# A change to a kernel

A Trainium2 kernel in raw Bass. Each change is traced through the code before it is run; then its result is given, and at the end why.

## The inputs

From the reference program:

~~~python
D_MODEL = 1024
BATCH = 1
SEQ = 512
DEPTH = 2
DEC_BATCH = 8
DEC_SEQ = 4
PAST_LEN = 2048
PAGE_SIZE = 128
N_EVEN = (DEPTH + 1) // 2
N_ODD = DEPTH // 2
CONV_K = 3
EPS = 1e-6
A_WIDTH = D_MODEL // 2
B_HEADS = 8
B_KV_HEADS = 2
B_GROUP = B_HEADS // B_KV_HEADS
B_HEAD_DIM = (D_MODEL // 2) // B_HEADS
WINDOW = 128
AB_SPLITS = [A_WIDTH, 2 * A_WIDTH, 3 * A_WIDTH, 3 * A_WIDTH + B_HEADS * B_HEAD_DIM,
             3 * A_WIDTH + (B_HEADS + B_KV_HEADS) * B_HEAD_DIM]
D_IN_AB = 3 * A_WIDTH + (B_HEADS + 2 * B_KV_HEADS) * B_HEAD_DIM
D_MIX_AB = A_WIDTH + B_HEADS * B_HEAD_DIM
C_HEADS = 8
C_DK = 128
C_DV = D_MODEL // C_HEADS
C_DK_T = C_HEADS * C_DK
C_DV_T = C_HEADS * C_DV
D_IN_C = 2 * C_DK_T + 2 * C_DV_T
HGRN_CHUNK = 64
D_FF = ((8 * D_MODEL // 3 + 255) // 256) * 256
kernel_name = 'hybrid_shortconv_swa_hgrn2_convffn_step'
_drawn_inputs = setup_inputs
def setup_inputs(seed: int = 0) -> dict:
    key = jax.random.key(seed)
    ks = jax.random.split(key, 24)
    f32 = jnp.float32
    def nrm(k, shape, scale=1.0):
        return scale * jax.random.normal(k, shape, f32)
    win_buf = min(WINDOW, PAST_LEN)
    return {
        'x_prompt': nrm(ks[0], (BATCH, SEQ, D_MODEL)),
        'x_sample': nrm(ks[1], (DEC_BATCH, DEC_SEQ, D_MODEL)),
        'state_conv_a': nrm(ks[2], (N_EVEN, DEC_BATCH, CONV_K - 1, A_WIDTH)),
        'cache_swa_k': nrm(ks[3], (N_EVEN, DEC_BATCH, win_buf, B_KV_HEADS, B_HEAD_DIM)),
        'cache_swa_v': nrm(ks[4], (N_EVEN, DEC_BATCH, win_buf, B_KV_HEADS, B_HEAD_DIM)),
        'state_hgrn': nrm(ks[5], (N_ODD, DEC_BATCH, C_HEADS, C_DK, C_DV), 0.3),
        'state_ffn_conv': nrm(ks[6], (DEPTH, DEC_BATCH, CONV_K - 1, D_FF), 0.5),
        'norm_mix_pre': 1.0 + nrm(ks[7], (DEPTH, D_MODEL), 0.02),
        'norm_mix_post': 1.0 + nrm(ks[8], (DEPTH, D_MODEL), 0.02),
        'norm_ffn_pre': 1.0 + nrm(ks[9], (DEPTH, D_MODEL), 0.02),
        'norm_ffn_post': 1.0 + nrm(ks[10], (DEPTH, D_MODEL), 0.02),
        'w_in_ab': nrm(ks[11], (N_EVEN, D_MODEL, D_IN_AB), D_MODEL ** -0.5),
        'conv_a_w': nrm(ks[12], (N_EVEN, CONV_K, A_WIDTH), CONV_K ** -0.5),
        'attn_sinks': nrm(ks[13], (N_EVEN, B_HEADS)),
        'w_out_ab': nrm(ks[14], (N_EVEN, D_MIX_AB, D_MODEL), D_MIX_AB ** -0.5),
        'w_in_c': nrm(ks[15], (N_ODD, D_MODEL, D_IN_C), D_MODEL ** -0.5),
        'hgrn_lb_logits': nrm(ks[16], (DEPTH, C_DK_T)),
        'hgrn_norm_g': 1.0 + nrm(ks[17], (N_ODD, C_DV), 0.02),
        'w_out_c': nrm(ks[18], (N_ODD, C_DV_T, D_MODEL), C_DV_T ** -0.5),
        'w_ffn_up': nrm(ks[19], (DEPTH, D_MODEL, 2 * D_FF), D_MODEL ** -0.5),
        'ffn_conv_w': nrm(ks[20], (DEPTH, CONV_K, D_FF), CONV_K ** -0.5),
        'w_ffn_down': nrm(ks[21], (DEPTH, D_FF, D_MODEL), D_FF ** -0.5),
    }
def setup_inputs(seed=0):
    import zlib
    import numpy as np
    out = dict(_drawn_inputs(seed))
    spreads = {}
    factors = {'norm_ffn_post': 2.914, 'hgrn_norm_g': 5.283}
    for name, (base, spread) in spreads.items():
        noise = np.random.default_rng([zlib.crc32(name.encode()), seed]).standard_normal(out[name].shape)
        drawn = base * np.exp(spread * noise) if base else spread * noise
        out[name] = __import__('jax').numpy.asarray(drawn.astype(out[name].dtype))
    for name, factor in factors.items():
        out[name] = (out[name] * factor).astype(out[name].dtype)
    return out
~~~

## The kernel

This version passes the check below. Parts that the changes do not touch are left out, as marked.

~~~python
from contextlib import ExitStack
import numpy as np
import concourse.bass as bass
from concourse import mybir
F32 = mybir.dt.float32
F32R = mybir.dt.float32r
I32 = mybir.dt.int32
ALU = mybir.AluOpType
ACT = mybir.ActivationFunctionType
AX_X = mybir.AxisListType.X
P = 128
D = 1024
TP, NB, TS = 512, 8, 4
T = TP + NB * TS
H = T // 2
KD = D // P
A_W = 512
CA = A_W // P
WIN = 128
NBLK = TP // WIN
HD = 64
GRP = 4
DFF = 2816
# ... lines 24 to 32 stand in the diff
PHASES = [("in_ab", 18, 8), ("out_ab", 8, 8), ("up0", 2 * KF, 8), ("down0", 2 * KD, KFH),
          ("in_c", 4 * HEADS, 8), ("out_c", 8, 8), ("up1", 2 * KF, 8), ("down1", 2 * KD, KFH)]
# ... lines 35 to 44 left out
V_LB = V_CONVF + 2 * 3 * KF
V_NG = V_LB + 16
V_SINK = V_NG + 1
V_SINKS = V_SINK + 8
NV = V_SINKS + 1
# ... lines 50 to 52 left out
def half_of(m):
    n, h = divmod(m, 2)
    kt = [k for name, u, k in PHASES if UNIT0[name] <= n < UNIT0[name] + u][0]
# ... lines 56 to 62 left out
def slot_of(n):
# ... lines 64 to 67 left out
        if n - UNIT0[name] in (2, 3):
            return (8, 4)[n - UNIT0[name] - 2]
# ... lines 70 to 75 stand in the diff
    def mark(self, ins):
        ins.then_inc(self.sem, 1)
# ... lines 78 to 80 left out
def shape_tables():
    slopes = np.exp2(-8.0 * np.arange(1, 9, dtype=np.float32) / 8)
    q, k = np.arange(P)[:, None], np.arange(2 * WIN)[None]
    dist = q + WIN - k
    ok = (dist >= 0) & (dist < WIN)
    bias = np.where(ok[:, None], -slopes[None, :, None] * dist[:, None], NEG).astype(np.float32)
    row = np.arange(P)
    g, j, t = row // 16 % 2, row // 4 % 4, row % 4
# ... lines 89 to 95 stand in the diff
    masks = np.stack(masks, 1).astype(np.int32)
    s, t = np.arange(NB * TS)[:, None], np.arange(NB * TS)[None]
    mask_s = ((s // TS == t // TS) & (s <= t)).astype(np.int32)
    own = (np.arange(3 * NB * TS)[:, None] % (NB * TS) // TS == np.arange(NB)[None]).astype(np.float32)
    own = np.repeat(own[:, :, None], P, 2)
    keep = np.ones((P, T), np.float32)
    keep[:, 0:TP:CH] = 0
    keep[:, TP::TS] = 0
    return {"c_ident": np.eye(P, dtype=np.float32), "c_bias": bias, "c_bias_s": bias_s,
            "c_masks": masks, "c_mask_s": mask_s, "c_own": own, "c_keep": keep}
def build(nc, dram):
    ctx = ExitStack()
    def sb(name, shape, dt=F32, at=ctx):
        return at.enter_context(nc.sbuf_tensor(name, shape, dt))
    def bank(name):
        return ctx.enter_context(nc.psum_tensor(name, [P, 512], F32))
    def sem(name):
        return ctx.enter_context(nc.semaphore(name))
    with ctx:
        x = sb("x", [P, KD, T])
        rstd = sb("rstd", [P, T])
        S = [sb(f"scratch{i}", [P, T]) for i in range(4)]
        vec = sb("vec", [P, NV])
# ... lines 119 to 122 left out
        ident = sb("ident", [P, P])
# ... lines 124 to 134 left out
        with ExitStack() as at:
# ... lines 136 to 143 left out
            with ExitStack() as a:
# ... lines 145 to 170 left out
                with ExitStack() as b:
                    Gk, G, qn, vv, gn, sg, eG, kd, qG, E1, E2 = [
# ... lines 173 to 185 stand in the diff
                    Snew = sb("Snew", [P, NB, P], F32, b)
                    vbd = sb("vbd", [3 * NB * TS, NB, P], F32R, b)
                    own = sb("own", [3 * NB * TS, NB, P], F32, b)
                    masks = sb("masks", [P, 1 + len(SPANS), CH], I32, b)
                    mask_s = sb("mask_s", [NB * TS, NB * TS], I32, b)
                    keep = sb("keep", [P, T], F32, b)
            with ExitStack() as a:
# ... lines 193 to 199 stand in the diff
        half_done = sem("half_done")
        cols_done = sem("cols_done")
# ... lines 202 to 245 left out
        C = {n: sem(n) for n in names}
# ... lines 247 to 258 left out
        def later(ap, span):
            return ap.rearrange("p (n a s) -> p n a s", a=2, s=span)[:, :, 1, :]
        R0, R1, R2 = [slice(i * NB * TS, (i + 1) * NB * TS) for i in range(3)]
# ... lines 262 to 266 left out
        block = ctx.enter_context(nc.Block())
        @block.sync
        def _(sp_q):
# ... lines 270 to 276 left out
            sp_q.dma_start(vec[:], dram["vec"]).then_inc(vec_in, 16)
            for name, units, kt_ in PHASES:
                if name == "in_ab":
                    for u in range(units):
# ... lines 281 to 283 left out
                        if u == 3:
                            sp_q.dma_start(ident[:], dram["c_ident"]).then_inc(const_in, 16)
# ... lines 286 to 316 left out
        def _(pe):
            def half(m, off, out, moving, kt_base, start, stop, tile_waits=None, ks=None, signal=1, ts=(0, 1), done=None):
# ... lines 319 to 322 left out
                for k in ks or range(kts):
# ... lines 324 to 328 left out
                    for q, (w, mv) in enumerate(passes):
                        for t in ts:
                            mm = pe.matmul(acc[out][:, t, 0:H], w[slot][:, wc], mv[:, kk_, t * H:(t + 1) * H],
# ... lines 332 to 418 left out
            def values_transposed(part):
# ... lines 420 to 423 left out
                else:
# ... lines 425 to 427 left out
                    for b in range(4):
                        c = TP + (b0 + b) * TS
                        mm = pe.transpose(A[4 - part][0:TS, b * P:(b + 1) * P], v_sb[:, c:c + TS], ident[:])
                mm.then_inc(vT_done, 1)
            def sample_scores():
# ... lines 433 to 435 left out
                for b in range(NB):
                    r = 32 * (b % 4)
                    mm = pe.matmul(A[b // 4][r:r + 32, 0:WIN + TS], qbd[:, b, :], kc[:, b, :], start=True, stop=True)
                mm.then_inc(s_done, 1)
            def sample_probs_transposed():
                pe.wait_ge(p_ready, 1)
                pe.wait_ge(vT_copied, 3)
                for c in range(2):
                    pe.transpose(A[2][:, c * P:(c + 1) * P], pr_s[:, c, 0:WIN], ident[:])
                    mm = pe.transpose(A[3][0:TS, c * P:(c + 1) * P], pr_s[:, c, WIN:WIN + TS], ident[:])
                mm.then_inc(pT_done, 1)
            def sample_out():
                pe.wait_ge(pT_copied, 2)
                for v, p, new in ((vc, pT_s, False), (vnew, pT_n, True)):
                    for b in range(NB):
                        for i in range(4):
                            rows, g = slice(32 * i, 32 * i + 32), 16 * (i // 2)
                            at, r = 32 * b + g, 32 * (b % 4) + g
                            mm = pe.matmul(A[2][rows, at:at + 16], v[:, b, rows], p[:, b // 4, r:r + 16],
                                           start=not new and b == 0, stop=new, skip_group_check=True)
                mm.then_inc(o_done, 1)
            def scores(s):
# ... lines 458 to 460 left out
                for j in range(2):
                    for g in range(2):
                        rows = slice(64 * g, 64 * g + 64)
                        mm = pe.matmul(A[g][:, j * 256 + lo_k:j * 256 + 256],
# ... lines 465 to 467 left out
            def probs_transposed(s):
# ... lines 469 to 472 left out
                for c in range(1 if s < 2 else 0, 2):
                    for j in range(GRP):
                        mm = pe.transpose(A[2 + c][:, j * P:(j + 1) * P], pr[s % 2][:, j, c * WIN:(c + 1) * WIN], ident[:])
                mm.then_inc(pT_done, 1)
            def attention_out(s):
# ... lines 478 to 480 left out
                for c in range(first, 2):
                    for g in range(2):
                        rows = slice(64 * g, 64 * g + 64)
                        mm = pe.matmul(A[2][rows, 0:256], vtok[:, n - 1 + c, rows], pT[:, c, 256 * g:256 * g + 256],
                                       start=c == first, stop=c == 1)
                mm.then_inc(o_done, 1)
# ... lines 487 to 524 left out
            def ffn(layer):
# ... lines 526 to 554 left out
                    down(i, False)
                down(KD // 2 - 1, False)
# ... lines 557 to 583 stand in the diff
                    if t == 0:
                        pe.wait_ge(C["diag_ready"], prev + 1)
                        pe.wait_ge(C["diag_exp"], 2 * prev + 2)
                        pe.wait_ge(C["kdT_copied"], prev + 1)
                        levels(prev, 0)
                        pe.wait_ge(C["v_hi"], prev + 1)
# ... lines 590 to 607 stand in the diff
                        for z in range(2):
                            pe.matmul(A[z][:, :], kt_s[:], vbd[:, 4 * z:4 * z + 4, :], start=True, stop=True
# ... lines 610 to 626 stand in the diff
                    if t == 4:
                        pe.wait_ge(C["snew_ready"], 2 * prev + 2)
                        pe.wait_ge(C["osq_ready"], prev + 1)
                        pe.matmul(A[0][:, 0:H], ones[:], S[2][:, 0:H], start=True, stop=True)
# ... lines 631 to 649 stand in the diff
                    pe.wait_ge(evac, TILE0["in_c"] + u - 1 + 4 * hd)
                    for e in range(2):
                        if prev is None and (u, e) == (2, 0):
# ... lines 653 to 676 left out
        def _(act):
            step = Steps(act_step)
            def split(m, off):
# ... lines 680 to 691 left out
                cols, to = slice(kt0 * P, (kt0 + kts) * P), half_at(slot, h_)
                act.copy(w_hi[slot][:, to:to + kts * P], raw[n % 4][:, cols]).then_inc(hi_ready, 1)
# ... lines 694 to 729 left out
            def sums_out(pre, t):
                act.wait_ge(sq_summed, 2 * pre - 1 + t)
                act.copy(S[2][:, cols(t)], A[2 + t][:, 0:H]).then_inc(sums_taken, 1)
# ... lines 733 to 775 left out
            def normalise(s):
                act.wait_ge(p_sum, 2 * s + 4)
                w = slice(WIN, 2 * WIN) if s < 2 else slice(0, 2 * WIN)
                for j in range(GRP):
                    i_ = act.activation(pr[s % 2][:, j, w], pr[s % 2][:, j, w], ACT.Copy,
# ... lines 781 to 894 left out
            def after_down(post, gain=None, name=None):
# ... lines 896 to 915 left out
                for k in range(KD):
# ... lines 917 to 922 left out
                    if k < 4:
                        to, table = ((keep, "c_keep"), (masks, "c_masks"), (mask_s, "c_mask_s"), (own, "c_own"))[k]
                        act.dma_start(to[:], dram[table]).then_inc(const_c, 16)
                    if k == 5:
                        act.dma_start(S0[:], dram["state0"][0, :, :, :]).then_inc(state0_in, 16)
# ... lines 928 to 932 left out
            def ffn(layer):
                name = f"up{layer}"
                def up(i, s_off, first=False):
                    for u in range(2):
                        pair = CA + KF * layer + u + 2 * i
                        for t in range(4):
# ... lines 939 to 953 left out
                            if t == 3:
# ... lines 955 to 958 left out
                                act.copy(g_hi[:, u + 2 * i, :], S[3][:]).then_inc(g_hi_ready, 1)
# ... lines 960 to 982 left out
            STEPS_C = 7
            def hgrn_tick(t, prev, cur):
                if prev is not None:
                    if t == 0:
                        act.wait_ge(C["gn_ready"], prev + 1)
                        step.mark(act.activation(sg[:], sg[:], ACT.Exp, scale=-1.0))
                        step.wait(act)
                        step.mark(act.activation(sg[:], sg[:], ACT.Ln, bias=1.0))
                        step.wait(act)
# ... lines 992 to 999 stand in the diff
                    if t == 4:
# ... lines 1001 to 1008 left out
                        act.dma_start(dram["o_sp"][prev, :, :], Sst[:, NCH - 1, :]).then_inc(state_out, 16)
                if cur is not None:
                    if t == 1:
# ... lines 1012 to 1014 left out
                        step.mark(act.activation(S[1][:], S[1][:], ACT.Ln, bias=1.0))
# ... lines 1016 to 1032 stand in the diff
                        act.wait_ge(C["ff_ready"], cur + 1)
                        act.activation(S[1][:], Gk[:], ACT.Ln).then_inc(C["lf_ready"], 1)
                    if t == 3:
                        act.wait_ge(C["G_ready"], cur + 1)
# ... lines 1037 to 1047 stand in the diff
                if cur is not None:
                    if t == 4:
# ... lines 1050 to 1058 stand in the diff
                    if t == 7:
                        act.wait_ge(state0_in, 16 * cur + 16)
                        act.wait_ge(C["eG_ready"], cur + 1)
                        if prev is not None:
                            act.wait_ge(state_out, 32 * prev + 32)
                        for b in range(NB):
                            last = TP + (b + 1) * TS - 1
# ... lines 1066 to 1071 stand in the diff
                        step.mark(act.copy(v_hi_s[:], A[2][R0, 0:P]))
                        step.wait(act)
                        act.copy(v3_s[R2, :], v_hi_s[:])
                        act.copy(v3_s[R0, :], v_hi_s[:]).then_inc(C["v_hi"], 1)
            def head(hd, prev, s_off):
                for t in range(8):
                    for q in halves_at(t, prev is None):
# ... lines 1079 to 1083 left out
            base = step.n
# ... lines 1085 to 1096 left out
        def _(dve):
            step = Steps(dve_step)
            def split(m, off):
# ... lines 1100 to 1105 left out
                cols, to = slice(kt0 * P, (kt0 + kts) * P), slice(half_at(slot, h_), half_at(slot, h_) + kts * P)
                dve.tensor_tensor(w_lo[slot][:, to], raw[n % 4][:, cols], w_hi[slot][:, to], ALU.subtract
                                  ).then_inc(lo_ready, 1)
            def col(c, k):
# ... lines 1110 to 1115 left out
            def conv(src, w0, w1, count, sample_count):
# ... lines 1117 to 1124 left out
                dve.scalar_tensor_tensor(ys, sp[:, :, 0:TS], w0, ys, ALU.mult, ALU.add).then_inc(conv_done, 1)
            def square_added(k):
                dve.wait_ge(sq_ready, k + 1)
                if k == 1:
                    dve.tensor_tensor(S[2][:], S[0][:], S[1][:], ALU.add).then_inc(sq_added, 2)
                else:
                    dve.wait_ge(sq_added, k)
                    dve.tensor_tensor(S[2][:], S[2][:], S[k % 2][:], ALU.add).then_inc(sq_added, 1)
# ... lines 1133 to 1319 left out
            def after_down(post, layer, u_done, name=None):
# ... lines 1321 to 1323 left out
                if pre == 4:
                    for t in range(2):
                        dve.wait_ge(rstd_ready, 2 * post + 1 + t)
                        scaled(0, t)
                        for k in range(KD):
                            at = step.n
# ... lines 1330 to 1353 left out
            def ffn(layer):
                name = f"up{layer}"
                def first_unit(t):
                    pair = CA + KF * layer
                    if t == 1:
# ... lines 1359 to 1361 left out
                        dve.tensor_tensor(S[0][:], S[0][:], rstd[:], ALU.mult).then_inc(rescaled, 1)
                        dve.wait_ge(rescaled, RESCALED[name] + 1)
                    else:
                        dve.wait_ge(gate_ready, pair + CA + 1)
                        dve.tensor_tensor(S[3][:], S[3][:], S[2][:], ALU.mult).then_inc(rescaled, 1)
                        dve.wait_ge(g_hi_ready, pair + 1)
                        dve.tensor_tensor(g_lo[:, 0, :], S[3][:], g_hi[:, 0, :], ALU.subtract).then_inc(g_ready, 1)
                def up(i, s_off, first=False):
                    for u in range(2):
# ... lines 1371 to 1373 left out
                        for t in range(4):
# ... lines 1375 to 1379 left out
                            if t == 1:
                                dve.wait_ge(half_done, 2 * UNIT0[name] + 4 * u + 2 + 8 * i)
                                dve.wait_ge(sp_ready, pair)
                                dve.tensor_tensor(tok2(S[0][:]), acc_v[0], tok2(rstd[:]), ALU.mult).then_inc(evac, 1)
                            if t == 2:
                                conv(S[0], col(w, j), col(w + KF, j), pair, pair)
                            if t == 3:
                                dve.wait_ge(half_done, 2 * UNIT0[name] + 4 * u + 4 + 8 * i)
                                dve.wait_ge(gate_ready, pair + CA + 1)
                                dve.tensor_tensor(tok2(S[3][:]), acc_v[1], tok2(S[2][:]), ALU.mult).then_inc(evac, 1)
# ... lines 1390 to 1392 left out
                base = step.n
                up(0, 0, True)
                per = step.n - base
                base = step.n
# ... lines 1397 to 1418 left out
            def level_ops(l, cur):
                v, g, gk = [z.rearrange("p (n a s) -> p n a s", a=2, s=SPANS[l]) for z in (lev[l][:], G[:, 0:TP], Gk[:, 0:TP])]
                mid = g[:, :, 0, SPANS[l] - 1:SPANS[l]].broadcast_to([P, TP // (2 * SPANS[l]), SPANS[l]])
# ... lines 1422 to 1428 stand in the diff
                dve.wait_ge(C["u_done"], prev + 1)
                step.mark(dve.tensor_copy(Sst[:, 0, :], A[0][:, 0:P]))
                for c in range(1, NCH):
# ... lines 1432 to 1438 stand in the diff
            def state_added(prev):
                dve.wait_ge(C["s0_scaled"], prev + 1)
                for z in range(2):
                    dve.wait_ge(C["us_done"], 2 * prev + 1 + z)
                    half_b = slice(4 * z, 4 * z + 4)
                    dve.tensor_tensor(Snew[:, half_b, :], Snew[:, half_b, :],
                                      A[z][:].rearrange("p (a b) -> p a b", a=4), ALU.add).then_inc(C["snew_ready"], 1)
            def kd_ops(cur):
                dve.wait_ge(C["G_ready"], cur + 1)
                step.mark(dve.tensor_tensor(Gk[:], G[:], S[0][:], ALU.add))
                step.wait(dve)
                gp, gk = [z[:, 0:TP].rearrange("p (c s) -> p c s", c=NCH) for z in (G, Gk)]
# ... lines 1451 to 1455 left out
            def diag_ops(cur):
                gs_ = sample(G[:, TP:T])
                g8 = G[:, 0:TP].rearrange("p (c s) -> p c s", s=8)
                for to, of in ((E1, G), (E2, Gk)):
                    dve.tensor_tensor(to[:, 0:TP].rearrange("p (c s) -> p c s", s=8),
                                      of[:, 0:TP].rearrange("p (c s) -> p c s", s=8),
                                      g8[:, :, 3:4].broadcast_to([P, TP // 8, 8]), ALU.subtract)
                    i_ = dve.tensor_tensor(sample(to[:, TP:T]), sample(of[:, TP:T]),
                                           gs_[:, :, 1:2].broadcast_to([P, NB, TS]), ALU.subtract)
                i_.then_inc(C["diag_diff"], 1)
            def kdT_lo(cur):
                dve.wait_ge(C["kdT_hi"], cur + 1)
                dve.tensor_tensor(kt_s[R2, :], A[1][R0, 0:P], kt_s[R0, :], ALU.subtract).then_inc(C["kdT_copied"], 1)
# ... lines 1469 to 1491 stand in the diff
                out = (S[0], qn, vv, gn)[u]
                if isinstance(cur, int) and cur == 0 and t == 1:
                    first_pair("in_c", (S[0][:], qn[:]))
                    dve.wait_ge(rstd_ready, 10)
                    dve.tensor_tensor(S[0][:], S[0][:], rstd[:], ALU.mult).then_inc(rescaled, 1)
                    dve.wait_ge(rescaled, RESCALED["in_c"] + 1)
                else:
# ... lines 1499 to 1501 left out
                    dve.tensor_tensor(tok2(out[:]), acc_v[u % 2], tok2(rstd[:]), ALU.mult).then_inc(evac, 1)
                if t == 1:
                    dve.wait_ge(evac, tile("in_c", 0) + 4 * cur)
                    dve.tensor_scalar(S[0][:], S[0][:], -80.0, None, ALU.max).then_inc(C["fl_ready"], 1)
                    if isinstance(cur, int) and cur == 0:
                        dve.tensor_tensor(qn[:], qn[:], rstd[:], ALU.mult).then_inc(rescaled, 1)
                        dve.wait_ge(rescaled, RESCALED["in_c"] + 2)
                if t == 7:
                    dve.wait_ge(evac, tile("in_c", 3) + 4 * cur)
                    dve.tensor_scalar(sg[:], gn[:], -80.0, None, ALU.max).then_inc(C["gn_ready"], 1)
            def hgrn_tick(t, prev, cur):
# ... lines 1513 to 1519 stand in the diff
                    if t == 1:
                        dve.wait_ge(C["v_lo"], prev + 1)
# ... lines 1522 to 1535 stand in the diff
                        dve.wait_ge(C["og_ready"], prev + 1)
# ... lines 1537 to 1543 stand in the diff
                if prev is not None and t == 3:
                    if cur is not None:
# ... lines 1546 to 1549 left out
                if cur is None:
                    return
                if t == 2:
# ... lines 1553 to 1562 left out
                    if prev is None:
# ... lines 1564 to 1566 left out
                    dve.tensor_tensor_scan(G[:], keep[:], S[1][:], 0.0, ALU.mult, ALU.add).then_inc(C["G_ready"], 1)
                if prev is None and t == 3:
                    kd_ops(cur)
                    diag_ops(cur)
                if t == 4:
                    level_ops(0, cur)
                    level_ops(1, cur)
# ... lines 1574 to 1590 stand in the diff
                    if t == 3 and prev is not None:
                        state_added(prev)
                    if t % 2 and not (first and t == 3):
                        head_out(t, hd)
                    if t == 7 and prev is not None:
                        dve.wait_ge(state_out, 32 * prev + 32)
                    for q in halves_at(t, prev is None):
                        if not (first and t == 1):
# ... lines 1599 to 1605 stand in the diff
            step.n = base + STEPS_C * (HEADS - 2)
            head(HEADS - 1, HEADS - 2, 8 * (HEADS - 1))
            assert step.n == base + STEPS_C * (HEADS - 1), step.n - base
# ... lines 1609 to 1613 left out
        @block.gpsimd
        def _(pool):
# ... lines 1616 to 1619 left out
            def add_squares(norm):
# ... lines 1621 to 1624 left out
                pool.tensor_tensor(S[2][:], S[0][:], S[1][:], ALU.add).then_inc(sq_added, 2)
                for t in range(2 if norm % 4 == 1 else 1):
                    q = cols(t) if norm % 4 == 1 else slice(0, T)
                    for k in range(2, KD - 1):
                        pool.wait_ge(sq_ready, SQ0[i] + 1 + k + (KD - 3) * t)
                        pool.wait_ge(sq_added, AD0[i] + k + (KD - 3) * t)
                        pool.tensor_tensor(S[2][:, q], S[2][:, q], S[k % 2][:, q], ALU.add).then_inc(sq_added, 1)
# ... lines 1632 to 1653 left out
            def normalise(s):
                pool.wait_ge(p_sum, 2 * s + 4)
                z = sm_s[:, 5, :].rearrange("p (c a) -> p c a", a=1).broadcast_to([P, 2, WIN + TS])
                pool.tensor_tensor(pr_s[:], pr_s[:], z, ALU.mult).then_inc(p_ready, 1)
            for m in range(12, 36):
                c, r = divmod(m - 12, 6)
                if r == 1:
                    pool.wait_ge(evac, tile("in_ab", 6 + 3 * c))
                    pool.tensor_tensor(S[0][:], S[0][:], rstd[:], ALU.mult).then_inc(gate_ready, 1)
                if r == 3:
                    conv_side(S[3], lambda: st_a[:, c, :, :], lambda: tail_a[:, c, :], c, tile("in_ab", 7 + 3 * c))
                if r == 4:
                    pool.wait_ge(conv_done, c + 1)
                    pool.tensor_tensor(S[1][:], S[1][:], rstd[:], ALU.mult).then_inc(gate_ready, 1)
# ... lines 1668 to 1670 left out
            def ffn(layer):
                base = step.n
                def gate(j, ready, count):
# ... lines 1674 to 1676 left out
                    pool.tensor_tensor(S[2][:], S[2][:], rstd[:], ALU.mult).then_inc(gate_ready, 1)
# ... lines 1678 to 1690 left out
            def hgrn(prev, cur):
                if prev is not None:
                    pool.wait_ge(C["sg_ready"], prev + 1)
                    pool.tensor_tensor(sg[:], sg[:], gn[:], ALU.mult).then_inc(C["gs_ready"], 1)
# ... lines 1695 to 1718 left out
def _layouts(a):
    f = {k: np.asarray(v) for k, v in a.items()}
    xt = np.concatenate([f["x_prompt"][0], f["x_sample"].reshape(NB * TS, D)], 0).T
    def units(w, cols, kt=8):
# ... lines 1723 to 1733 left out
    rows = np.concatenate([A_W + p for p in pair] + [np.arange(A_W)])
# ... lines 1735 to 1745 left out
    row = np.arange(P)
# ... lines 1747 to 1784 left out
~~~

## The check

Each version is built for the chip and then run in the instruction-level simulator with its race detector on. The run must end, and the outputs must be finite and agree with the reference within bounds. A version can fail by a data race, a semaphore race, a deadlock, NaN or inf, wrong values, a read of memory that it has not written, or a refusal by the build. The simulator fills memory that was never written with NaN and refuses most reads of bytes that still belong to an earlier tile.

## Change 1, to the kernel above

~~~diff
--- before.py
+++ after.py
@@ -24,9 +24,10 @@
 KF = DFF // P
 KFH = KF // 2
 HEADS = 8
-CH = 128
+CH = 64
 NCH = TP // CH
-SPANS = (64, 32, 16, 8)
+SPANS = (32, 16, 8)
+LEVELS = len(SPANS)
 EPS = 1e-6
 F_FLOOR = 2e-9
 NEG = -1e30
@@ -70,6 +71,10 @@
     return n % 2
 def half_at(slot, h):
     return h * (HALF if slot < 2 else 4 * P)
+def chunks(ap):
+    return ap.rearrange("p (a s) -> p a s", a=2)
+def out_chunks(banks):
+    return banks[:, :, 0:TP // 2]
 class Steps:
     def __init__(self, sem):
         self.sem, self.n = sem, 0
@@ -89,7 +94,7 @@
     dist = t[:, None] + WIN - np.arange(WIN + TS)[None]
     ok = (dist >= 0) & (dist < WIN)
     bias_s = np.where(ok, -slopes[4 * g + j][:, None] * dist, NEG).astype(np.float32)
-    s, t = np.arange(CH)[:, None], np.arange(CH)[None]
+    s, t = np.arange(P)[:, None] % CH, np.arange(CH)[None]
     masks = [(s // 8 == t // 8) & (s <= t)]
     for h in SPANS:
         masks.append((s // (2 * h) == t // (2 * h)) & (s % (2 * h) < h) & (t % (2 * h) >= h))
@@ -173,13 +178,13 @@
                         sb(f"c_{n}", [P, T], F32, b)
                         for n in ("Gk", "G", "qn", "vv", "gn", "sg", "eG", "kd", "qG", "E1", "E2")]
                     lev = [sb(f"lev{i}", [P, TP], F32, b) for i in range(len(SPANS))]
-                    AT = sb("AT", [P, TP], F32, b)
+                    AT = sb("AT", [P, TP // 2], F32, b)
                     AT_s = sb("AT_s", [NB * TS, NB * TS], F32, b)
                     Sst = sb("Sst", [P, NCH, P], F32, b)
-                    vt = sb("vt", [P, NCH, P], F32, b)
+                    vt = sb("vt", [P, NBLK, P], F32, b)
                     vt_s = sb("vt_s", [NB * TS, P], F32, b)
                     v_hi_s = sb("v_hi_s", [NB * TS, P], F32R, b)
-                    kt = sb("kt", [P, NCH, P], F32, b)
+                    kt = sb("kt", [P, NBLK, P], F32, b)
                     kt_s = sb("kt_s", [3 * NB * TS, P], F32R, b)
                     v3_s = sb("v3_s", [3 * NB * TS, P], F32, b)
                     S0 = sb("S0", [P, NB, P], F32, b)
@@ -193,7 +198,9 @@
                 g_hi = sb("g_hi", [P, KF, T], F32R, a)
                 g_lo = sb("g_lo", [P, KF, T], F32R, a)
         acc = [ctx.enter_context(nc.psum_tensor(f"acc{i}", [P, 2, 512], F32)) for i in range(2)]
-        A = [bank(f"aux{i}") for i in range(4)]
+        A = [bank(f"aux{i}") for i in range(2)]
+        A23 = ctx.enter_context(nc.psum_tensor("aux23", [P, 2, 512], F32))
+        A += [A23[:, 0, :], A23[:, 1, :]]
         raw_ready = [sem(f"raw_ready{i}") for i in range(4)]
         hi_ready = sem("hi_ready")
         lo_ready = sem("lo_ready")
@@ -557,27 +564,23 @@
                 if layer == 1:
                     stats(norm + 1, 1)
             ffn(0)
+            def of_chunk(c):
+                return slice(CH * (c % 2), CH * (c % 2) + CH)
             def levels(hd, which):
-                b = (1, 2, 3, 0, 1)[which]
-                lhs, rhs = (E2, E1) if which == 0 else (lev[which - 1], lev[which - 1])
-                for c in range(NCH):
-                    cs = slice(c * CH, (c + 1) * CH)
-                    if which == 1:
-                        mm = pe.matmul(A[b][64 * (c % 2):64 * (c % 2) + 64, 64 * (c // 2):64 * (c // 2) + 64],
-                                       lhs[:, c * CH:c * CH + 64], lhs[:, c * CH + 64:(c + 1) * CH], start=True, stop=True)
-                    elif which == 2:
-                        for n in range(2):
-                            at, col = 32 * (2 * n + c % 2), c * CH + 64 * n
-                            mm = pe.matmul(A[b][at:at + 32, 32 * (c // 2):32 * (c // 2) + 32], lhs[:, col:col + 32],
-                                           lhs[:, col + 32:col + 64], start=True, stop=True)
-                    else:
-                        for n in range(4):
-                            rows, block = slice(32 * n, 32 * n + 32), slice(c * CH + 32 * n, c * CH + 32 * n + 32)
-                            out, moving = A[b][rows, block], rhs[:, block]
-                            if which:
-                                out = A[b][rows, c * 64 + 16 * n:c * 64 + 16 * n + 16]
-                                moving = later(moving, SPANS[which - 1])
-                            mm = pe.matmul(out, lhs[:, block], moving, start=True, stop=True)
+                if which == 1:
+                    for c in range(NCH):
+                        at, col, to = 32 * (c % 4), c * CH, 64 + 32 * (c // 4)
+                        mm = pe.matmul(A[3][at:at + 32, to:to + 32], lev[0][:, col:col + 32],
+                                       lev[0][:, col + 32:col + 64], start=True, stop=True)
+                else:
+                    for n in range(TP // 32):
+                        rows, block = slice(32 * (n % 4), 32 * (n % 4) + 32), slice(32 * n, 32 * n + 32)
+                        if which == 0:
+                            to, lhs, moving = 64 * (n // 4) + 32 * (n % 2), E2[:, block], E1[:, block]
+                        else:
+                            to, lhs = P * (which - 2) + 32 * (n // 4) + 16 * (n % 2), lev[which - 1][:, block]
+                            moving = later(lhs, SPANS[which - 1])
+                        mm = pe.matmul(A[1][rows, to:to + (16 if which else 32)], lhs, moving, start=True, stop=True)
                 mm.then_inc(C["al_done"], 1)
             def hgrn_tick(t, prev, cur):
                 if prev is not None:
@@ -590,18 +593,17 @@
                         pe.matmul(A[3][0:NB * TS, 0:NB * TS], E2[:, TP:T], E1[:, TP:T], start=True, stop=True
                                   ).then_inc(C["al_done"], 1)
                         for c in range(NCH):
-                            mm = pe.matmul(A[0][:, c * P:(c + 1) * P], kt[:, c, :], vt[:, c, :], start=True, stop=True)
+                            rows, n = of_chunk(c), c // 2
+                            mm = pe.matmul(A[2 * (c % 2)][:, n * P:(n + 1) * P], kt[rows, n, :], vt[rows, n, :],
+                                           start=True, stop=True)
                         mm.then_inc(C["u_done"], 1)
                     if t == 1:
-                        pe.wait_ge(C["lev_ready"], 4 * prev + 4)
+                        pe.wait_ge(C["lev_ready"], LEVELS * prev + LEVELS)
                         pe.wait_ge(C["al_taken"], 4 * prev + 2)
-                        levels(prev, 1)
-                        levels(prev, 2)
-                    if t == 2:
+                        for which in range(1, 1 + LEVELS):
+                            levels(prev, which)
+                    if t == 3:
                         pe.wait_ge(C["st_ready"], prev + 1)
-                        levels(prev, 3)
-                        levels(prev, 4)
-                    if t == 3:
                         pe.wait_ge(C["al_copied"], prev + 1)
                         pe.wait_ge(C["al_taken"], 4 * prev + 4)
                         pe.wait_ge(C["vbd_ready"], prev + 1)
@@ -610,17 +612,21 @@
                                       ).then_inc(C["us_done"], 1)
                         pe.wait_ge(C["qG_ready"], prev + 1)
                         pe.wait_ge(state0_in, 16 * prev + 16)
-                        for c in range(NCH):
-                            cs = slice(c * CH, (c + 1) * CH)
-                            mm = pe.matmul(A[3][:, cs], vt[:, c, :], AT[:, cs], start=True, stop=c == 0)
-                            if c:
-                                mm = pe.matmul(A[3][:, cs], Sst[:, c - 1, :], qG[:, cs], start=False, stop=True)
-                        pe.matmul(A[2][:, 0:NB * TS], vt_s[:], AT_s[:], start=True, stop=False,
+                        for c in (0, 5, 2, 7, 1, 4, 3, 6):
+                            rows, n, to = of_chunk(c), c // 2, c % 4 * CH
+                            pe.matmul(A[2 + c // 4][:, to:to + CH], vt[rows, n, :], AT[rows, n * CH:(n + 1) * CH],
+                                      start=c in (0, 5), stop=c == 0, skip_group_check=True)
+                        for c in range(1, NCH):
+                            to = c % 4 * CH
+                            pe.matmul(A[2 + c // 4][:, to:to + CH], Sst[:, c - 1, :], qG[:, c * CH:(c + 1) * CH],
+                                      start=False, stop=True, skip_group_check=True)
+                        pe.matmul(A[2][:, TP // 2:TP // 2 + NB * TS], vt_s[:], AT_s[:], start=False, stop=False,
                                   skip_group_check=True)
                         for b in range(NB):
                             for i in range(4):
                                 rows = slice(32 * i, 32 * i + 32)
-                                mm = pe.matmul(A[2][rows, b * TS:(b + 1) * TS], S0[:, b, rows],
+                                to = TP // 2 + b * TS
+                                mm = pe.matmul(A[2][rows, to:to + TS], S0[:, b, rows],
                                                qG[:, TP + b * TS:TP + (b + 1) * TS],
                                                start=False, stop=True, skip_group_check=True)
                         mm.then_inc(C["oc_done"], 1)
@@ -631,19 +637,19 @@
                         pe.matmul(A[1][:, 0:H], ones[:], S[2][:, H:T], start=True, stop=True
                                   ).then_inc(C["ostat_done"], 1)
                 if cur is not None:
-                    if t == (6 if prev is None else 5):
+                    if t == 6:
                         pe.wait_ge(C["kd_ready"], cur + 1)
                         if prev is not None:
                             pe.wait_ge(C["ors_ready"], prev + 1)
-                        for c in range(NCH):
-                            pe.transpose(A[0][:, c * P:(c + 1) * P], kd[:, c * CH:(c + 1) * CH], ident[:])
+                        for c in range(NBLK):
+                            pe.transpose(A[0][:, c * P:(c + 1) * P], kd[:, c * P:(c + 1) * P], ident[:])
                         pe.transpose(A[1][0:NB * TS, 0:P], kd[:, TP:T], ident[:]).then_inc(C["kdT_done"], 1)
                     if t == 6:
                         pe.wait_ge(evac, tile("in_c", 2) + 4 * cur)
                         if prev is not None:
                             pe.wait_ge(C["og_ready"], prev + 1)
-                        for c in range(NCH):
-                            pe.transpose(A[3][:, c * P:(c + 1) * P], vv[:, c * CH:(c + 1) * CH], ident[:])
+                        for c in range(NBLK):
+                            pe.transpose(A[3][:, c * P:(c + 1) * P], vv[:, c * P:(c + 1) * P], ident[:])
                         pe.transpose(A[2][0:NB * TS, 0:P], vv[:, TP:T], ident[:]).then_inc(C["vcT_done"], 1)
             def head(hd, prev, units):
                 for u in units:
@@ -992,8 +998,9 @@
                         act.activation(sg[:], sg[:], ACT.Exp, scale=-1.0).then_inc(C["sg_ready"], 1)
                     if t == 3:
                         act.wait_ge(C["oc_done"], prev + 1)
-                        act.activation(S[2][:, 0:TP], A[3][:], ACT.Square)
-                        act.activation(S[2][:, TP:T], A[2][:, 0:NB * TS], ACT.Square).then_inc(C["osq_ready"], 1)
+                        act.activation(chunks(S[2][:, 0:TP]), out_chunks(A23), ACT.Square)
+                        act.activation(S[2][:, TP:T], A[2][:, TP // 2:TP // 2 + NB * TS], ACT.Square
+                                       ).then_inc(C["osq_ready"], 1)
                         if cur is not None:
                             act.wait_ge(C["s0_scaled"], prev + 1)
                             act.dma_start(S0[:], dram["state0"][cur, :, :, :]).then_inc(state0_in, 16)
@@ -1016,17 +1023,12 @@
                         step.wait(act)
                         act.activation(Gk[:], S[1][:], ACT.Exp, scale=-1.0).then_inc(C["sig_ready"], 1)
                 if prev is not None and t == 1:
-                    wide_, narrow = [z[:, 0:s].rearrange("p (c s) -> p c s", c=2) for z, s in ((A[2], 128), (A[3], 64))]
-                    pairs = AT[:].rearrange("p (c r t) -> p r c t", c=2, r=2)
+                    at, al = AT[:].rearrange("p (n t) -> p n t", t=CH), A[3][:, 64:128].rearrange("p (n t) -> p n t", t=32)
                     act.wait_ge(C["al_taken"], 4 * prev + 2)
-                    act.wait_ge(C["al_done"], 6 * prev + 3)
-                    for z in range(2):
-                        act.copy(pairs[0:64, z, :, 64:128], wide_[64 * z:64 * z + 64])
-                    act.wait_ge(C["al_done"], 6 * prev + 4)
-                    for n in range(2):
-                        for z in range(2):
-                            i_ = act.copy(pairs[64 * n:64 * n + 32, z, :, 64 * n + 32:64 * n + 64],
-                                          narrow[32 * (2 * n + z):32 * (2 * n + z) + 32])
+                    act.wait_ge(C["al_done"], 5 * prev + 3)
+                    for z in range(4):
+                        to = 64 * (z % 2)
+                        i_ = act.copy(at[to:to + 32, z // 2::2, 32:64], al[32 * z:32 * z + 32])
                     i_.then_inc(C["al_copied"], 1)
                 if cur is not None:
                     if t == 2:
@@ -1037,11 +1039,6 @@
                         act.activation(eG[:], G[:], ACT.Exp).then_inc(C["eG_ready"], 1)
                         act.wait_ge(C["kd_diff"], cur + 1)
                         act.activation(kd[:], kd[:], ACT.Exp).then_inc(C["kd_ready"], 1)
-                    if t == 5:
-                        act.wait_ge(C["kdT_done"], cur + 1)
-                        act.copy(kt[:].rearrange("p a b -> p (a b)"), A[0][:])
-                        act.copy(kt_s[R1, :], A[1][R0, 0:P])
-                        act.copy(kt_s[R0, :], A[1][R0, 0:P]).then_inc(C["kdT_hi"], 1)
                 if prev is not None and t == 5:
                     act.wait_ge(C["oy_ready"], prev + 1)
                     act.copy(y_hi[:, prev, :], S[3][:]).then_inc(C["oy_hi"], 1)
@@ -1050,9 +1047,9 @@
                         act.wait_ge(C["diag_diff"], cur + 1)
                         act.activation(E1[:], E1[:], ACT.Exp).then_inc(C["diag_exp"], 1)
                         act.activation(E2[:], E2[:], ACT.Exp, scale=-1.0).then_inc(C["diag_exp"], 1)
-                    if 4 <= t <= 7:
+                    if 4 <= t < 4 + LEVELS:
                         l = t - 4
-                        act.wait_ge(C["lev_diff"], 4 * cur + l + 1)
+                        act.wait_ge(C["lev_diff"], LEVELS * cur + l + 1)
                         v = lev[l][:].rearrange("p (n a s) -> p n a s", a=2, s=SPANS[l])
                         act.activation(v[:, :, 0, :], v[:, :, 0, :], ACT.Exp, scale=-1.0)
                         act.activation(v[:, :, 1, :], v[:, :, 1, :], ACT.Exp).then_inc(C["lev_exp"], 1)
@@ -1066,6 +1063,10 @@
                             i_ = act.activation(Snew[:, b, :], S0[:, b, :], ACT.Copy, scale=eG[:, last:last + 1])
                         i_.then_inc(C["s0_scaled"], 1)
                     if t == 6:
+                        act.wait_ge(C["kdT_done"], cur + 1)
+                        act.copy(kt[:].rearrange("p a b -> p (a b)"), A[0][:])
+                        act.copy(kt_s[R1, :], A[1][R0, 0:P])
+                        act.copy(kt_s[R0, :], A[1][R0, 0:P]).then_inc(C["kdT_hi"], 1)
                         act.wait_ge(C["vcT_done"], cur + 1)
                         act.copy(vt[:].rearrange("p a b -> p (a b)"), A[3][:])
                         act.copy(vt_s[:], A[2][R0, 0:P]).then_inc(C["vcT_copied"], 1)
@@ -1422,7 +1423,7 @@
                 dve.tensor_tensor(v[:, :, 0, :], gk[:, :, 0, :], mid, ALU.subtract)
                 dve.tensor_tensor(v[:, :, 1, :], g[:, :, 1, :], mid, ALU.subtract).then_inc(C["lev_diff"], 1)
             def level_q(l, cur):
-                dve.wait_ge(C["lev_exp"], 4 * cur + l + 1)
+                dve.wait_ge(C["lev_exp"], LEVELS * cur + l + 1)
                 v, q = [z.rearrange("p (n a s) -> p n a s", a=2, s=SPANS[l]) for z in (lev[l][:], qn[:, 0:TP])]
                 dve.tensor_tensor(v[:, :, 1, :], v[:, :, 1, :], q[:, :, 1, :], ALU.mult).then_inc(C["lev_ready"], 1)
             def states(prev):
@@ -1432,7 +1433,7 @@
                     step.wait(dve)
                     i_ = dve.scalar_tensor_tensor(Sst[:, c, :], Sst[:, c - 1, :],
                                                   eG[:, (c + 1) * CH - 1:(c + 1) * CH],
-                                                  A[0][:, c * P:(c + 1) * P], ALU.mult, ALU.add)
+                                                  A[2 * (c % 2)][:, c // 2 * P:(c // 2 + 1) * P], ALU.mult, ALU.add)
                     if c < NCH - 1:
                         step.mark(i_)
                 i_.then_inc(C["st_ready"], 1)
@@ -1469,23 +1470,21 @@
             def came(b, which):
                 dve.tensor_copy(arrival[0:NB * TS, which:which + 1], A[b][0:NB * TS, 0:1])
             def take_level(prev, which):
-                b = (1, None, None, 0, 1)[which]
-                order = (0, None, None, 2, 3)[which]
-                dve.wait_ge(C["al_done"], 6 * prev + which + 1 + (which > 0))
-                if order:
+                dve.wait_ge(C["al_done"], 5 * prev + (5 if which else 1))
+                if which:
                     dve.wait_ge(C["al_copied"], prev + 1)
-                    dve.wait_ge(C["al_taken"], 4 * prev + order)
-                came(b, which)
+                    dve.wait_ge(C["al_taken"], 4 * prev + which)
+                came(1, which)
                 if which == 0:
-                    at, al = [z[:].rearrange("p (c t) -> p c t", c=NCH) for z in (AT, A[b])]
-                    mask = masks[:, 0:1, :].broadcast_to([P, NCH, CH])
+                    at, al = [z.rearrange("p (c t) -> p c t", t=CH) for z in (AT[:], A[1][:, 0:TP // 2])]
+                    mask = masks[:, 0:1, :].broadcast_to([P, NBLK, CH])
                 else:
                     span = SPANS[which - 1]
                     n = CH // (2 * span)
-                    at = later(AT[:], span).rearrange("p (c n) s -> p c n s", c=NCH)
-                    al = A[b][:, 0:TP // 2].rearrange("p (c n s) -> p c n s", c=NCH, s=span)
+                    at = later(AT[:], span).rearrange("p (c n) s -> p c n s", c=NBLK)
+                    al = A[1][:, P * (which - 2):P * (which - 1)].rearrange("p (c n s) -> p c n s", c=NBLK, s=span)
                     mask = later(masks[:, which, :], span).rearrange("p (c n) s -> p c n s", c=1)
-                    mask = mask.broadcast_to([P, NCH, n, span])
+                    mask = mask.broadcast_to([P, NBLK, n, span])
                 dve.copy_predicated(at, mask, al).then_inc(C["al_taken"], 1)
             def head_out(t, cur):
                 u = t // 2
@@ -1513,7 +1512,7 @@
                 if prev is not None:
                     if t == 0:
                         take_level(prev, 0)
-                        dve.wait_ge(C["al_done"], 6 * prev + 2)
+                        dve.wait_ge(C["al_done"], 5 * prev + 2)
                         came(3, 5)
                         dve.copy_predicated(AT_s[:], mask_s[:], A[3][0:NB * TS, 0:NB * TS]).then_inc(C["al_taken"], 1)
                         states(prev)
@@ -1522,14 +1521,14 @@
                         v3 = v3_s[:].rearrange("p (a b) -> p a b", a=1).broadcast_to([3 * NB * TS, NB, P])
                         dve.tensor_tensor(vbd[:], v3, own[:], ALU.mult).then_inc(C["vbd_ready"], 1)
                     if t == 2:
+                        take_level(prev, 2)
                         take_level(prev, 3)
-                        take_level(prev, 4)
                     if t == 4:
                         dve.wait_ge(C["osq_ready"], prev + 1)
                         dve.wait_ge(C["gs_ready"], prev + 1)
-                        dve.scalar_tensor_tensor(sg[:, 0:TP], A[3][:], vec[:, V_NG:V_NG + 1], sg[:, 0:TP],
-                                                 ALU.mult, ALU.mult)
-                        dve.scalar_tensor_tensor(sg[:, TP:T], A[2][:, 0:NB * TS], vec[:, V_NG:V_NG + 1],
+                        dve.scalar_tensor_tensor(chunks(sg[:, 0:TP]), out_chunks(A23), vec[:, V_NG:V_NG + 1],
+                                                 chunks(sg[:, 0:TP]), ALU.mult, ALU.mult)
+                        dve.scalar_tensor_tensor(sg[:, TP:T], A[2][:, TP // 2:TP // 2 + NB * TS], vec[:, V_NG:V_NG + 1],
                                                  sg[:, TP:T], ALU.mult, ALU.mult).then_inc(C["og_ready"], 1)
                     if t == 5:
                         dve.wait_ge(C["ors_ready"], prev + 1)
@@ -1537,7 +1536,6 @@
                         dve.tensor_tensor(S[3][:], S[3][:], sg[:], ALU.mult).then_inc(C["oy_ready"], 1)
                         if cur is not None:
                             level_ops(2, cur)
-                            kdT_lo(cur)
                         dve.wait_ge(C["oy_hi"], prev + 1)
                         dve.tensor_tensor(y_lo[:, prev, :], S[3][:], y_hi[:, prev, :], ALU.subtract
                                           ).then_inc(C["oy_lo"], 1)
@@ -1574,17 +1572,14 @@
                 if t == 5:
                     if prev is None:
                         level_ops(2, cur)
-                    if prev is None:
-                        kdT_lo(cur)
                     level_q(0, cur)
                 if t == 6:
-                    level_ops(3, cur)
                     level_q(1, cur)
+                    kdT_lo(cur)
                     dve.wait_ge(C["v_hi"], cur + 1)
                     dve.tensor_tensor(v3_s[R1, :], vt_s[:], v_hi_s[:], ALU.subtract).then_inc(C["v_lo"], 1)
                 if t == 7:
                     level_q(2, cur)
-                    level_q(3, cur)
             def head(hd, prev, s_off):
                 for t in range(8):
                     first = prev is None and t < 4
@@ -1599,7 +1594,7 @@
                             split(2 * UNIT0["in_c"] + q + s_off, 8 * hd if s_off == 0 else 0)
                     hgrn_tick(t, prev, hd)
             head(0, None, 0)
-            base, STEPS_C = step.n, 5
+            base, STEPS_C = step.n, 9
             with dve.Fori(1, HEADS - 1) as hd:
                 step.n = base + STEPS_C * (hd - 1)
                 head(hd, hd - 1, 0)
~~~

### Trace

1. The hunks in order.
 - `CH` becomes 64, so `NCH`=8. `SPANS`=(32,16,8), `LEVELS`=3, and `NBLK` stays 4.
 - New helpers `chunks` and `out_chunks`.
 - Mask rows are taken modulo 64.
 - `AT` shrinks to 256 columns; `vt` and `kt` use `NBLK`.
 - `A[2]`, `A[3]` become views of the two-bank `A23`.
 - PE: new `levels`; u products go to `A[0]` and `A[2]`; levels 1 to 3 all run at t=1; outputs are spread over `A[2]`, `A[3]`; sample output sits at columns 256:288; the kd transpose moves to t=6.
 - ACT: two-bank Square, four level copies, kdT copies at t=6, three level exponentials.
 - DVE: states read two banks; `take_level` is rewritten; `al_done` counts 5 per head; `kdT_lo` moves to t=6; `STEPS_C`=9.

2. Space. `acc` takes four banks, `A[0]`, `A[1]` two and `A23` two: eight. In SBUF, `lev` loses 2048 bytes, `AT` 1024 and `masks` 1536, while `Sst` gains 2048. It shrinks.

3. Level 0 layout. For n=0 the target is rows 0:32, columns 0:32. For n=7, rows 96:128, `64*1+32`=96:128. For n=15, rows 96:128, columns 224:256. Row is token modulo 128 and column is 64*block plus token modulo 64, exactly what `AT[rows, n*CH:(n+1)*CH]` needs. Off-diagonal blocks keep stale bank contents. `A[1]` columns 0:272 were already written by the sums of `ones`, and the mask with s = row%64 is false there, so no stale value is stored.

4. Level 1 layout. For c=0: rows 0:32, columns 64:96. For c=3: rows 96:128, columns 64:96. For c=7: rows 96:128, columns 96:128. The copy with z=3 writes `at[64:96, 1::2, 32:64]`, blocks 1 and 3, which are chunks 3 and 7. With z=0 it writes blocks 0 and 2, chunks 0 and 4. Shapes are [32,2,32] on both sides, and start partitions are multiples of 32.

5. Levels 2 and 3. Span 16: n=15 writes columns 96+16=112:128. The reader views `A[1][:, 0:128]` as (4,2,16), column 32c+16n. Span 8 begins at 128, the moving operand is [P,2,8], and the reader views (4,4,8). `later(AT[:], 16)` is [P,8,16], split to 4×2; for span 8 it is [P,16,8], split to 4×4. Masks 2 and 3 match those spans. Index 1 is handled by ACT as a full rectangle, valid since s<32<=t.

6. Are the level semaphores consistent? `al_done` per head: level 0, sample, then three levels, which is 5. For prev=0, ACT waits 3, DVE waits 1, 2, 5, 5. For prev=6 they are 33, 31, 32, 35. `al_taken` still rises by 4: level 0, sample, levels 2 and 3, gated by `4*prev+which` = +2 and +3. `lev_diff`, `lev_exp`, `lev_ready` each count 3 per head, and PE waits 3*prev+3. No printed wait keeps the old factor.

7. Does a bank meet two engines? PE writes levels 2 and 3 to `A[1]` after `al_taken` 4*prev+2, when level 0 is taken. ACT meanwhile reads `A[3]`, and DVE `states` reads `A[0]` and `A[2]`. DVE touches `A[1]` again only at `al_done` +5. At t=3 PE waits for `st_ready`, `al_copied` and `al_taken` +4 before any write to the four banks. No overlap is left.

8. The new `A[2]` write at t=0 is the moved access. The earlier contents are the vv transposes, read into `vt_s` and `v_hi_s`. ACT marks the last such read, waits, then increments `v_hi`, and PE has `pe.wait_ge(C["v_hi"], prev + 1)` before the u products. That line closes it. `A[0]` is covered by `kdT_copied`, since `kdT_lo` follows `kdT_hi`.

9. Row tiles. The Trainium skill, in its PSUM page, says two TensorE writes from different row tiles into one bank collide. The u products put rows 0:64 in `A[0]` and rows 64:128 in `A[2]`, so the tiles have separate banks. For outputs, order 0,5,2,7,1,4,3,6 gives (bank, tile): (2,0),(3,64),(2,0),(3,64),(2,64),(3,0),(2,64),(3,0). At the crossover c=1 follows c=7 on the same tile; c=4 then follows c=1 in issue order. Neighbouring products in different tiles always name different banks. The TensorE page also says matmuls start and end in program order. A same-bank pair from different tiles, such as c=2 and c=1, has c=7 between them, and c=7 occupies c=1's own tile. The later state products use all rows.

10. Accumulation bits. c=0 starts bank 2 and c=5 starts bank 3, each first in its bank, on all 128 partitions. By the same PSUM page that clears the whole bank's bits, so c=2, 1, 3 and the sample columns 256:288 overwrite. State products for c=1..7 then add to set bits; c=0 gets none. `vt_s` covers all four quadrants of columns 256:288 before the `S0` products add.

11. States. c=1 reads `A[2][:, 0:128]`, c=2 reads `A[0][:, 128:256]`, c=7 reads `A[2][:, 384:512]`, matching `c//2` placement. Marks are one copy plus c=1..6, seven against three before, so 5+4=9. `keep` resets every 64 tokens. `Sst[:, NCH-1, :]` is the final state. Each step has one PSUM input.

12. Can the moved kdT work form a cycle? PE t=6 needs `kd_ready` (ACT t=3), `ors_ready`, the evacuation at DVE t=5 and `og_ready` (DVE t=4). ACT t=6 then copies, and DVE t=6 does `level_q(1)` (exp at ACT t=5), then `kdT_lo`, then the `v_hi` wait. ACT t=6 needs `lev_diff` 3*cur+3, given by DVE t=5. DVE t=7 needs the exp from ACT t=6. No cycle.

13. Reuse across heads. `lev` is rewritten at t=4, after DVE has seen all `al_done` at t=2. `kt` is rewritten after `kdT_done`, which follows prev's u products and state update on PE. `AT` for the next head follows `osq_ready`, hence `oc_done`.

14. Two-bank reads. `out_chunks(A23)` is [P,2,256], against `chunks(S[2][:, 0:TP])` of the same shape. The advanced-details page of the Trainium skill allows one instruction to read several PSUM banks. DVE waits for `osq_ready` first, and PE reuses the banks only after `og_ready`.

15. The zeroing of `AT`, the tail of `kd_ops` and some waits are left out. Printed lines use `NCH` there, and nothing printed contradicts 64. The riskiest new access is the mixed row-tile output into `A[2]` and `A[3]`, closed by the order tuple and the two starts. The forecast is that the version passes, with leftover risk in unprinted constants and in view indexing.

Verdict before the run: it passes the check (chance of passing: 82 in 100).

### Result

The version failed with a data race.

~~~text
PsumBankConflict: PSUM bank conflict (core 0): PE WRITE(aux23) and the earlier PE WRITE(aux23) both use PSUM bank 6, partitions 0-31, and nothing orders them: the earlier instruction is PE instruction #5048 and engine PE is only synchronized with PE instructions through #5019. PSUM collision: two Tensor Engine matmuls from different row tiles (stationary operands at SBUF partitions 0 and 64, tiling mode 64x128) write the same PSUM bank quadrant (partitions 0-127 and 0-127) without ordering. The PE array runs different row tiles of one tiling mode concurrently; on trn2 this is NRT error 1004 (PSUM_COLLISION) at 4 or more fp32 columns per matmul and silently wrong sums at 1-2 columns.
Prior Instruction I-4091 :  PE Matmult out=[dt.float32@aux23_set+128:[[1024, 128], [1, 64]]] in=[dt.float32@AT_set+64:[[256, 64], [1, 64]], dt.float32@vt_set+128:[[512, 64], [1, 128]]] start_tensor_calc=False stop_tensor_calc=False tile_size=(64, 128) tile_position=(0, 0) 
Current Instruction I-4093 :  PE Matmult out=[dt.float32@aux23_set+64:[[1024, 128], [1, 64]]] in=[dt.float32@AT_set+16384:[[256, 64], [1, 64]], dt.float32@vt_set+32768:[[512, 64], [1, 128]]] start_tensor_calc=False stop_tensor_calc=False tile_size=(64, 128) tile_position=(64, 0) 
~~~

## Trying a fix

The message names two `vt`/`AT` matmuls into `aux23` bank 6. The earlier, row tile 0 at offset 128, is c=2; the current, row tile 64 at offset 64, is c=1. PE is synchronized only through #5019, before the earlier #5048. `A[2 + c // 4]` puts even and odd chunks, hence both row tiles, in each bank. In the order (0, 5, 2, 7, 1, 4, 3, 6) only c=7 stands between them, and queue order does not order different row tiles of one tiling mode. Bank 7 has the same slip with c=7 and c=4. A completed wait, an explicit drain or one bank per row tile would repair it. Choosing the bank by `c % 2` cures both banks without a semaphore; the state products and both readers must follow. The printed u products already separate their tiles.

~~~diff
--- before.py
+++ after.py
@@ -73,7 +73,7 @@
     return h * (HALF if slot < 2 else 4 * P)
 def chunks(ap):
-    return ap.rearrange("p (a s) -> p a s", a=2)
+    return ap.rearrange("p (n a s) -> p a n s", a=2, s=CH)
 def out_chunks(banks):
-    return banks[:, :, 0:TP // 2]
+    return banks[:, :, 0:TP // 2].rearrange("p a (n s) -> p a n s", s=CH)
 class Steps:
     def __init__(self, sem):
@@ -613,11 +613,11 @@
                         pe.wait_ge(C["qG_ready"], prev + 1)
                         pe.wait_ge(state0_in, 16 * prev + 16)
-                        for c in (0, 5, 2, 7, 1, 4, 3, 6):
-                            rows, n, to = of_chunk(c), c // 2, c % 4 * CH
-                            pe.matmul(A[2 + c // 4][:, to:to + CH], vt[rows, n, :], AT[rows, n * CH:(n + 1) * CH],
-                                      start=c in (0, 5), stop=c == 0, skip_group_check=True)
+                        for c in range(NCH):
+                            rows, n, to = of_chunk(c), c // 2, c // 2 * CH
+                            pe.matmul(A[2 + c % 2][:, to:to + CH], vt[rows, n, :], AT[rows, n * CH:(n + 1) * CH],
+                                      start=c < 2, stop=c == 0, skip_group_check=True)
                         for c in range(1, NCH):
-                            to = c % 4 * CH
-                            pe.matmul(A[2 + c // 4][:, to:to + CH], Sst[:, c - 1, :], qG[:, c * CH:(c + 1) * CH],
+                            to = c // 2 * CH
+                            pe.matmul(A[2 + c % 2][:, to:to + CH], Sst[:, c - 1, :], qG[:, c * CH:(c + 1) * CH],
                                       start=False, stop=True, skip_group_check=True)
                         pe.matmul(A[2][:, TP // 2:TP // 2 + NB * TS], vt_s[:], AT_s[:], start=False, stop=False,
~~~

Rows 0:64 now write only `A[2]` and rows 64:128 only `A[3]`; c=0 and c=1 start their banks before other products. Columns 0:256 hold four chunks per bank, so the sample columns stay free. Both views are [P,2,4,64] and restore token order, with no new semaphore count or space. The main risks are the extra access-pattern dimension in the Square and `scalar_tensor_tensor`, and a later fault that this race hid. Chance of passing: 88 in 100.

The patched version was refused by the build.

~~~text
AssertionError: scalar_tensor_tensor: in1 lowers to [[544, 128], [64, 2], [128, 4], [1, 64]], which has 3 free dimensions of more than one element; the compiler back end takes at most two besides the partition dimension (contiguous dimensions merge: slice or rearrange the operand so that they do, or issue one scalar_tensor_tensor per outer index) (the compiler back end: "ScalarTensorTensor instruction requires 2D or 3D inputs")
  line 1097, in build: @block.vector
  line 1600, in _: head(hd, hd - 1, 0)
  line 1595, in head: hgrn_tick(t, prev, hd)
  line 1529, in hgrn_tick: dve.scalar_tensor_tensor(chunks(sg[:, 0:TP]), out_chunks(A23), vec[:, V_NG:V_NG + 1],
~~~

### A second try, on top of the first

The run shows that the first try's patch fell short in shape. The build stopped before simulation, so it has neither confirmed nor refuted the bank cure. With banks chosen by `c % 2`, `chunks(sg[:, 0:TP])` became dimensions 2, 4 and 64 with steps 64, 128 and 1. None of these merge, because chunks of one parity are 128 tokens apart, and `scalar_tensor_tensor` accepts at most two free dimensions. The message names `in1`; the output is the same view, so it has the same fault. A repair must issue one instruction per bank, with views [P,4,64]. The sample instruction stays last and keeps the only `og_ready` increment. The ACT Square with the same views drew no refusal, and the message's limit is stated for `scalar_tensor_tensor`, so it stays whole.

~~~diff
--- before.py
+++ after.py
@@ -1527,6 +1527,8 @@
                         dve.wait_ge(C["osq_ready"], prev + 1)
                         dve.wait_ge(C["gs_ready"], prev + 1)
-                        dve.scalar_tensor_tensor(chunks(sg[:, 0:TP]), out_chunks(A23), vec[:, V_NG:V_NG + 1],
-                                                 chunks(sg[:, 0:TP]), ALU.mult, ALU.mult)
+                        for z in range(2):
+                            part = chunks(sg[:, 0:TP])[:, z, :, :]
+                            dve.scalar_tensor_tensor(part, out_chunks(A23)[:, z, :, :], vec[:, V_NG:V_NG + 1],
+                                                     part, ALU.mult, ALU.mult)
                         dve.scalar_tensor_tensor(sg[:, TP:T], A[2][:, TP // 2:TP // 2 + NB * TS], vec[:, V_NG:V_NG + 1],
                                                  sg[:, TP:T], ALU.mult, ALU.mult).then_inc(C["og_ready"], 1)
~~~

Each DVE instruction now has free dimensions 4 and 64 and reads one bank. The two cover disjoint tokens, and the final sample instruction still signals `og_ready`, so no count moves. The bank-per-tile placement from the first patch still answers the race. What remains is a possible later refusal of the four-dimensional Square and any fault beyond the t=3 outputs, since the simulator has not yet run past them. Chance of passing: 88 in 100.

The patched version passed the check.

The run confirms the build, the values and the absence of a reported race; the patched version was not run on a chip. The patch cures the fault by giving each row tile of these outputs its own bank. It gives up the single two-bank DVE read. "Rows 64:128 only `A[3]`" holds for the outputs alone: u products from those rows write `A[2]`. "A repair must issue one instruction per bank" is too strict: one per chunk pair also fits the limit.

## Why change 1 failed

The PSUM page gives the rule: different row tiles may not access one bank at the same time, and software must synchronise them. Before the change these products contracted over all 128 partitions, so they had no row tiles. The build added its own limit: two free dimensions per `scalar_tensor_tensor` operand. The hazard is real on trn2; whether this spaced pair overlaps in time was not run.

The trace in hindsight. Step 9 went wrong. It found the right rule and listed every (bank, tile) pair correctly, then closed with "c=7 occupies c=1's own tile". It assumed that an intervening matmul on c=1's tile means that c=2 has finished writing. Matmuls that start and end in program order can still overlap: the TensorE page shows row tiles about 4 ns apart and says that one matmul's drain overlaps the next one's fill. Only an order on completion separates two writes from different row tiles of one tiling mode into one bank quadrant.

The step's own list, with (2,0) for c=2 and (2,64) for c=1, already held the conflict. Testing neighbours was too weak, because the rule concerns any unordered pair from different row tiles of one tiling mode in a bank quadrant. Step 15 then named this access as the riskiest and closed it by the order tuple, which orders no completion. The counts of steps 5, 6 and 11 hold in the patched version too.

To carry over. When matmuls are cut to contract over only part of the 128 partitions, list the row tile, tiling mode and PSUM bank quadrant of each, and for different row tiles of one tiling mode that write the same quadrant require separate banks, or a wait on completion or an explicit drain between them. Interleaving them in issue order is not such a wait.
